# A change to a kernel

A Trainium2 kernel in Tile. Each change is traced through the code before it is run; then its result is given, and at the end why.

## The inputs

From the reference program:

~~~python
D_MODEL = 1024
BATCH = 1
SEQ = 1024
DEPTH = 2
D_INNER = 2 * D_MODEL
D_MLSTM = D_INNER // 2
D_RET = D_INNER - D_MLSTM
N_HEADS_MLSTM = 4
N_HEADS_RET = 4
HD_M = D_MLSTM // N_HEADS_MLSTM
HD_R = D_RET // N_HEADS_RET
CONV_K = 4
CHUNK = 64
EPS = 1e-6
ROPE_BASE = 10000.0
D_IN_PROJ = 5 * D_MLSTM + 2 * N_HEADS_MLSTM + 4 * D_RET
kernel_name = 'hybrid_mlstm_retention_parallel_heads'
_drawn_inputs = setup_inputs
def setup_inputs(seed: int = 0) -> dict:
    key = jax.random.key(seed)
    ks = jax.random.split(key, 16)
    f32 = jnp.float32
    x = jax.random.normal(ks[0], (BATCH, SEQ, D_MODEL), f32)
    c = jax.random.normal(ks[1], (BATCH, D_MODEL), f32)
    offset = jax.random.randint(ks[2], (BATCH, 1), 0, 4096, dtype=jnp.int32)
    positions = offset + jnp.arange(SEQ, dtype=jnp.int32)[None, :]
    w_ada = jax.random.normal(ks[3], (DEPTH, D_MODEL, 3 * D_MODEL), f32) * (0.5 * D_MODEL ** -0.5)
    b_ada = jax.random.normal(ks[4], (DEPTH, 3 * D_MODEL), f32) * 0.02
    norm_g = 1.0 + 0.02 * jax.random.normal(ks[5], (DEPTH, D_MODEL), f32)
    w_in = jax.random.normal(ks[6], (DEPTH, D_MODEL, D_IN_PROJ), f32) * (D_MODEL ** -0.5)
    conv_w = jax.random.normal(ks[7], (DEPTH, CONV_K, 2 * D_MLSTM), f32) * (CONV_K ** -0.5)
    conv_b = jax.random.normal(ks[8], (DEPTH, 2 * D_MLSTM), f32) * 0.02
    b_igate = jax.random.normal(ks[9], (DEPTH, N_HEADS_MLSTM), f32) * 0.1
    b_fgate = (jnp.linspace(3.0, 6.0, N_HEADS_MLSTM, dtype=f32)[None, :]
               + 0.1 * jax.random.normal(ks[10], (DEPTH, N_HEADS_MLSTM), f32))
    gn_m = 1.0 + 0.02 * jax.random.normal(ks[11], (DEPTH, D_MLSTM), f32)
    gn_r = 1.0 + 0.02 * jax.random.normal(ks[12], (DEPTH, D_RET), f32)
    w_out = jax.random.normal(ks[13], (DEPTH, D_INNER, D_MODEL), f32) * (D_INNER ** -0.5)
    final_g = 1.0 + 0.02 * jax.random.normal(ks[14], (D_MODEL,), f32)
    return {'x': x, 'c': c, 'positions': positions, 'w_ada': w_ada, 'b_ada': b_ada,
            'norm_g': norm_g, 'w_in': w_in, 'conv_w': conv_w, 'conv_b': conv_b,
            'b_igate': b_igate, 'b_fgate': b_fgate, 'gn_m': gn_m, 'gn_r': gn_r,
            'w_out': w_out, 'final_g': final_g}
def setup_inputs(seed=0):
    import zlib
    import numpy as np
    out = dict(_drawn_inputs(seed))
    spreads = {}
    factors = {'norm_g': 6.316,
     'conv_b': 64.0,
     'b_igate': 200.0,
     'gn_m': 22.254,
     'gn_r': 8.0,
     'final_g': 24.489}
    for name, (base, spread) in spreads.items():
        noise = np.random.default_rng([zlib.crc32(name.encode()), seed]).standard_normal(out[name].shape)
        drawn = base * np.exp(spread * noise) if base else spread * noise
        out[name] = __import__('jax').numpy.asarray(drawn.astype(out[name].dtype))
    for name, factor in factors.items():
        out[name] = (out[name] * factor).astype(out[name].dtype)
    return out
~~~

## The kernel

This version passes the check below. Parts that the changes do not touch are left out, as marked.

~~~python
import math
from contextlib import ExitStack
import numpy as np
import concourse.bass as bass
import concourse.tile as tile
from concourse import mybir
from concourse.masks import make_identity
from concourse._compat import with_exitstack
F32 = mybir.dt.float32
F32R = mybir.dt.float32r
I32 = mybir.dt.int32
AF = mybir.ActivationFunctionType
ALU = mybir.AluOpType
PSUM = bass.MemoryType.PSUM
DRAM = bass.MemoryType.DRAM
P = 128
D = 1024
T = 1024
DEPTH = 2
HD = 256
NH = 4
KT = D // P
HALF = 512
CH = 256
NCH = T // CH
EPS = 1e-6
OFF_MQ, OFF_MK, OFF_MV, OFF_MO, OFF_MZ, OFF_I = 0, 1024, 2048, 3072, 4096, 5120
OFF_RQ, OFF_RK, OFF_RV, OFF_RZ = 5128, 6152, 7176, 8200
MAG_Q = 1.5 * 2.0 ** 17
MAG_I = 1.5 * 2.0 ** 23
BIG = 1e30
WHOLE = (0, 3)
def place(t):
    return t % 2 if t // 2 in WHOLE else 0
def span(j):
    return CH if j in WHOLE else P
GAMMA = [1.0 - 2.0 ** (-5.0 - h) for h in range(NH)]
C_FREQ = 0
C_GS = 1
C_EPS = 9
N_CONST = 17
def shape_constants():
    c = np.zeros((P, N_CONST), np.float32)
    step = np.arange(128, dtype=np.float32) * (np.float32(1.0) / np.float32(127.0))
    c[:, C_FREQ] = np.float32(1.0) / (10000.0 ** step.astype(np.float64)).astype(np.float32)
    p = np.arange(P, dtype=np.float64)
    for h in range(NH):
        for tt in range(2):
            c[:, C_GS + 2 * h + tt] = GAMMA[h] ** (-(p + 128 * tt))
            c[:, C_EPS + 2 * h + tt] = EPS * 256.0 * GAMMA[h] ** (-2.0 * (p + 128 * tt))
    return c
def two_pi_split():
    c = 1.0 / (2.0 * math.pi)
    def top(v):
        m, e = math.frexp(v)
        return math.ldexp(round(m * 4096.0) / 4096.0, e)
    c1 = top(c)
    c2 = top(c - c1)
    return c1, c2, float(np.float32(c - c1 - c2))
@with_exitstack
def tile_hybrid_trunk(ctx, tc, x, xt, c, positions, w_ada, b_ada, norm_g, w_in, conv_w, conv_b,
                      b_igate, b_fgate, gn_m, gn_r, w_out, final_g, consts, out):
    nc = tc.nc
    V, A, G, PE, Q = nc.vector, nc.scalar, nc.gpsimd, nc.tensor, nc.sync
    x = x[0]
    out = out[0]
    cst = ctx.enter_context(tc.tile_pool(name="cst", bufs=1))
    big = ctx.enter_context(tc.tile_pool(name="big", bufs=62))
    wrk = ctx.enter_context(tc.tile_pool(name="wrk", bufs=2))
    dpool = ctx.enter_context(tc.tile_pool(name="dram", bufs=1, space=DRAM))
    pp = ctx.enter_context(tc.tile_pool(name="pp", bufs=4, space=PSUM))
    pa = ctx.enter_context(tc.tile_pool(name="pa", bufs=4, space=PSUM))
    uid = [0]
    def nm(s):
        uid[0] += 1
        return f"{s}_{uid[0]}"
    def bt(dt=F32, n=512):
        return big.tile([P, n], dt, tag="b", name=nm("b"))
    def wt(tag, n, bufs, dt=F32):
        return wrk.tile([P, n], dt, tag=tag, bufs=bufs, name=nm(tag))
    def ps_a():
        return pa.tile([P, 512], F32, tag="a", name=nm("pa"))
    def ps_p():
        return pp.tile([P, 512], F32, tag="p", name=nm("pp"))
    def f(ap):
        return ap.bitcast(F32)
    clock = [0]
    pending = []
    def launch(gen, delay=0):
        uid[0] += 1
        pending.append([clock[0] + delay, uid[0], gen])
    def tick():
        clock[0] += 1
        while True:
            due = [p for p in pending if p[0] <= clock[0]]
            if not due:
                return
            p = min(due, key=lambda q: (q[0], q[1]))
            try:
                p[0] = clock[0] + next(p[2])
            except StopIteration:
                pending.remove(p)
    def drain():
        while pending:
            tick()
    def run_units(gen):
        for _ in gen:
            tick()
    def mm3(o, lt, rt, start, stop):
        PE.matmul(o, lt[0], rt[0], start=start, stop=False)
        PE.matmul(o, lt[0], rt[1], start=False, stop=False)
        PE.matmul(o, lt[1], rt[0], start=False, stop=stop)
    ident = cst.tile([P, P], F32, tag="ident", name="ident")
    make_identity(nc, ident)
    ones = cst.tile([P, 1], F32, tag="ones", name="ones")
    V.memset(ones, 1.0)
    mhalf = cst.tile([P, 4], F32, tag="mhalf", name="mhalf")
    V.memset(mhalf, -0.5)
    rmask = cst.tile([P, 384], F32, tag="rmask", name="rmask")
    V.memset(rmask, 1.0)
    ones_r = cst.tile([P, P], F32R, tag="ones_r", name="ones_r")
# ... lines 122 to 124 left out
    kc = cst.tile([P, N_CONST], F32, tag="kc", name="kc")
    Q.dma_start(kc, consts)
    xdr = [dpool.tile([D, HALF], F32, name=f"xdr{i}") for i in range(2)]
    ndr = [[[dpool.tile([8, 32, HALF], F32, name=f"ndr{l}_{h}_{i}") for i in range(2)] for h in range(8)]
           for l in range(DEPTH)]
    gdr = [[[[dpool.tile([P, HALF], F32, name=f"gdr{l}_{h}_{m}_{i}") for i in range(2)] for m in range(2)]
            for h in range(8)] for l in range(DEPTH)]
    kdr = [[[dpool.tile([HD, HALF], F32, name=f"kdr{l}_{h}_{i}") for i in range(2)] for h in range(8)]
           for l in range(DEPTH)]
    mdr = [dpool.tile([NH, T], F32, name=f"mdr{l}") for l in range(DEPTH)]
    cols = [None, None]
    gsh = [cst.tile([P, 2, KT], F32, tag=f"gsh{l}", name=f"gsh{l}") for l in range(DEPTH)]
    def load_ada_rows(l):
        rows = wt("rows", P, 2)
        Q.dma_start(rows[0:8, :], norm_g[l].rearrange("(r c) -> r c", c=P))
        Q.dma_start(rows[8:32, :], b_ada[l].rearrange("(r c) -> r c", c=P))
        return rows
    def load_head_rows(l):
        rows = wt("rows", P, 2)
        Q.dma_start(rows[0:16, :], conv_b[l].rearrange("(r c) -> r c", c=P))
        Q.dma_start(rows[16:80, :], conv_w[l].rearrange("t (r c) -> (t r) c", c=P))
        Q.dma_start(rows[80:88, :], gn_m[l].rearrange("(r c) -> r c", c=P))
        Q.dma_start(rows[88:96, :], gn_r[l].rearrange("(r c) -> r c", c=P))
        bg = cst.tile([P, 1], F32, tag=f"bg{l}", name=f"bg{l}")
        Q.dma_start(bg[0:4, :], b_fgate[l].unsqueeze(1))
        Q.dma_start(bg[32:36, :], b_igate[l].unsqueeze(1))
        return rows, bg
    def ada_cols(l, rows):
        cl = cst.tile([P, P], F32, tag=f"cols{l}", name=f"cols{l}")
        bg = None
        pt = ps_a()
        PE.transpose(pt[:, 0:32], rows[0:32, :], ident[0:32, 0:32])
        V.tensor_copy(cl[:, 0:8], pt[:, 0:8])
        V.tensor_copy(cl[:, 104:128], pt[:, 8:32])
        cols[l] = (cl, bg)
    def head_cols(l, rb):
        rows, bg = rb
        cl = cols[l][0]
        pt = ps_a()
        PE.transpose(pt[:, 0:96], rows[0:96, :], ident[0:96, 0:96])
        V.tensor_copy(cl[:, 8:88], pt[:, 0:80])
        V.tensor_scalar(cl[:, 88:96], pt[:, 80:88], 0.25, None, ALU.mult)
        V.tensor_scalar(cl[:, 96:104], pt[:, 88:96], 0.5, None, ALU.mult)
        cols[l] = (cl, bg)
    def gn_col(l, h, ct):
        return cols[l][0][:, 88 + 2 * h + ct:89 + 2 * h + ct]
    cact = cst.tile([P, KT], F32, tag="cact", name="cact")
    cth = cst.tile([P, KT], F32, tag="cth", name="cth")
    def load_cact(crow):
        pt = ps_a()
        PE.transpose(pt[:, 0:8], crow[0:8, :], ident[0:8, 0:8])
        A.activation(cth, pt[:, 0:8], AF.Tanh, scale=0.5)
        V.scalar_tensor_tensor(cact, cth, 1.0, pt[:, 0:8], ALU.add, ALU.mult)
        V.tensor_scalar(cact, cact, 0.5, None, ALU.mult)
    def finish_gsh(l, k, n, psh, psc):
        cl = cols[l][0]
        V.tensor_tensor(gsh[l][:, 1, k:k + n], psh, cl[:, 104 + k:104 + k + n], ALU.add)
        t1 = wt("sm1", 4, 2)[:, 0:n]
        V.scalar_tensor_tensor(t1, psc, 1.0, cl[:, 112 + k:112 + k + n], ALU.add, ALU.add)
        V.tensor_tensor(gsh[l][:, 0, k:k + n], t1, cl[:, k:k + n], ALU.mult)
    def ada_load(l, g):
        raws = []
        for kk in range(KT):
            raw = bt()
            Q.dma_start(raw.rearrange("p (w c) -> p w c", w=2),
                        w_ada[l, kk * P:(kk + 1) * P].rearrange("p (w c) -> p w c", c=D)[:, 0:2, g * 256:(g + 1) * 256])
            raws.append(raw)
        return raws
    def ada_group(raws, acc, kks):
        for kk in kks:
            if kk == 0:
                V.tensor_scalar(acc, raws[0], cact[:, 0:1], None, ALU.mult)
            else:
                V.scalar_tensor_tensor(acc, raws[kk], cact[:, kk:kk + 1], acc, ALU.mult, ALU.add)
    def ada_sums(l, g, acc, pt):
        for which in range(2):
            for i in range(2):
                PE.matmul(pt[:, 4 * g + 2 * which + i:4 * g + 2 * which + i + 1],
                          acc[:, which * 256 + i * P:which * 256 + (i + 1) * P], ones, start=True, stop=True)
# ... lines 204 to 219 left out
        for half in range(2):
# ... lines 221 to 231 left out
    def gate_rows(l, res):
        for half in range(2):
            accs = []
            yield from ada_rows(l, 2 * D + half * 512, accs)
            brow = wt("th", 512, 5)
            Q.dma_start(brow[0:1, :], b_ada[l, 2 * D + half * 512:2 * D + (half + 1) * 512].unsqueeze(0))
            yield 1
            acc = accs[0]
            V.tensor_tensor(acc[0:1, :], acc[0:1, :], brow[0:1, :], ALU.add)
            yield 1
            a2 = (wt("wH", 512, 6, F32R), wt("wL", 512, 6, F32R))
            split_to(a2, acc)
            yield 2
            pt = ps_a()
            for i in range(2):
                PE.matmul(pt, ones_r, a2[i], start=i == 0, stop=i == 1)
            g = bt()
            V.tensor_copy(g, pt)
            res.append(g)
    def gate_cols(l, gcol):
        for half in range(2):
            accs = []
            yield from ada_rows(l, 2 * D + half * 512, accs)
            yield 2
            pt = ps_a()
            for i in range(4):
                PE.matmul(pt[:, i:i + 1], accs[0][:, i * P:(i + 1) * P], ones, start=True, stop=True)
            V.tensor_tensor(gcol[:, 4 * half:4 * half + 4], pt[:, 0:4],
                            cols[l][0][:, 120 + 4 * half:124 + 4 * half], ALU.add)
            yield 1
    def norm_scale(xt, sst, ccs=(0, 1), act_rows=(), rows=range(4)):
        for tt in rows:
            for cc in ccs:
                if tt in act_rows:
                    A.activation(xt[tt][cc], xt[tt][cc], AF.Copy, scale=sst[tt])
                else:
                    V.tensor_scalar(xt[tt][cc], xt[tt][cc], sst[tt], None, ALU.mult)
    def norm_transpose(xt, k):
        pt = ps_a()
        for tt in range(4):
            PE.transpose(pt[:, tt * P:(tt + 1) * P], xt[tt][k // 4][:, (k % 4) * P:(k % 4 + 1) * P], ident)
        return pt
    def norm_evac(l, pt, k, on_act=False):
        hf = wt("acc", 512, 4)
        if on_act:
            A.activation(hf, pt, AF.Identity, scale=gsh[l][:, 0, k:k + 1], bias=gsh[l][:, 1, k:k + 1])
        else:
            V.tensor_scalar(hf, pt, gsh[l][:, 0, k:k + 1], gsh[l][:, 1, k:k + 1], ALU.mult, ALU.add)
        return hf
    def load_w_raw(src, c0, n):
        kk = 512 // n
        raws = []
        for p in range(KT // kk):
            raw = wt("raw", 512, 4)
            Q.dma_start(raw.rearrange("p (a b) -> p a b", a=kk),
                        src[p * kk * P:(p + 1) * kk * P, c0:c0 + n].rearrange("(a p) b -> p a b", p=P))
            raws.append(raw)
            yield raw
    def split_w(raw, n, eng=G):
        wH, wL = wt("wH", 512, 6, F32R), wt("wL", 512, 6, F32R)
        split_to((wH, wL), raw, eng)
        return [(wH[:, a * n:(a + 1) * n], wL[:, a * n:(a + 1) * n]) for a in range(512 // n)]
    def load_w(src, c0, n):
        res = []
        for raw in load_w_raw(src, c0, n):
            res += split_w(raw, n)
        return res
    def half_block(pt, w, hT, half, k0, k1):
        for k in range(k0, k1):
            mm3(pt, w[k], hT[k][half], k == 0, k == KT - 1)
    def proj_units(w, hT, evac):
        for half in range(2):
            pt = ps_p()
            for k0 in (0, 4):
                half_block(pt, w, hT, half, k0, k0 + 4)
                if k0:
                    evac(half, pt)
                yield
    rdr = [[dpool.tile([P, HALF], F32, name=f"rdr{i}{j}") for i in range(2)] for j in range(2)]
    def rotary_tables():
        c1, c2, c3 = two_pi_split()
        tiles = [wt("g", 512, 6) for _ in range(3)]
        ang, turn, tmp, rnd, a1, pos = (t[:, i * CH:(i + 1) * CH] for t in tiles for i in range(2))
        a2 = ang
        for n in range(4):
            i, cs = n // 2, slice((n % 2) * CH, (n % 2 + 1) * CH)
            Q.dma_start(pos.bitcast(I32), positions[0:1, n * CH:(n + 1) * CH].to_broadcast([P, CH]))
            yield 2
            V.tensor_copy(ang, pos.bitcast(I32))
            V.tensor_scalar(ang, ang, kc[:, C_FREQ:C_FREQ + 1], None, ALU.mult)
            V.tensor_copy(a1.bitcast(F32R), ang)
            yield 1
            V.tensor_tensor(a2, ang, a1, ALU.subtract)
            V.tensor_scalar(turn, a1, c3, None, ALU.mult)
            yield 1
            V.scalar_tensor_tensor(turn, a2, c3, turn, ALU.mult, ALU.add)
            V.scalar_tensor_tensor(turn, a2, c2, turn, ALU.mult, ALU.add)
            yield 1
            for src, cc in ((a1, c2), (a2, c1), (a1, c1)):
                V.tensor_scalar(tmp, src, cc, None, ALU.mult)
                V.tensor_scalar(rnd, tmp, MAG_I, -MAG_I, ALU.add, ALU.add)
                yield 1
                V.tensor_tensor(tmp, tmp, rnd, ALU.subtract)
                V.tensor_tensor(turn, turn, tmp, ALU.add)
                yield 1
            parts = ((1, 0.0, tmp), (0, 0.25, a1))
            for which, sh, dst in parts:
                if sh:
                    V.tensor_scalar(turn, turn, sh, None, ALU.add)
                V.tensor_scalar(rnd, turn, MAG_I, -MAG_I, ALU.add, ALU.add)
                V.tensor_tensor(dst, turn, rnd, ALU.subtract)
                yield 1
                V.tensor_scalar(dst, dst, 0.49999994, -0.49999994, ALU.min, ALU.max)
            yield 2
            for which, sh, dst in parts:
                Q.dma_start(rdr[which][i][:, cs], dst)
            yield 2
    def v0_gates(l):
        gr = wt("wgr", KT * 8, 1)
        Q.dma_start(gr.rearrange("p (k g) -> p k g", k=KT),
                    w_in[l, :, OFF_I:OFF_I + 8].rearrange("(k p) g -> p k g", p=P))
        return gr
    def v0_raw(l, k):
        raw = wt("raw", 512, 4)[:, 0:HD]
        Q.dma_start(raw, w_in[l, k * P:(k + 1) * P, OFF_MV:OFF_MV + HD])
        return raw
    def v0_split(gr, raw, k):
        wH, wL = bt(F32R, HD + 8), bt(F32R, HD + 8)
        split_to((wH[:, HD:], wL[:, HD:]), gr[:, k * 8:(k + 1) * 8])
        split_to((wH[:, 0:HD], wL[:, 0:HD]), raw)
        return wH, wL
    def load_v0(l):
        gr = v0_gates(l)
        return [v0_split(gr, v0_raw(l, k), k) for k in range(KT)]
    def v0_units(l, w, hT, vraw, pgs):
        g8 = wt("g8", 8 * 36, 1)
        V.memset(g8, 0.0)
        for t in range(8):
# ... lines 370 to 373 left out
            for k in range(KT):
                hH, hL = hT[k][t // 4]
                mm3(pt[:, 0:HD + 8], (hH[:, ts], hL[:, ts]), w[k], k == 0, k == KT - 1)
            A.copy(vraw[t // 2][:, (t % 2) * HD:(t % 2 + 1) * HD], pt[:, 0:HD])
            V.tensor_copy(g8[:, 36 * t:36 * t + 4], pt[:, HD + 4:HD + 8])
            V.tensor_copy(g8[:, 36 * t + 32:36 * t + 36], pt[:, HD:HD + 4])
            yield
        for half in range(2):
            pg = ps_a()
            for i in range(4):
                t = half * 4 + i
                PE.transpose(pg[0:36, i * P:(i + 1) * P], g8[:, 36 * t:36 * t + 36], ident)
            pgs.append(pg)
    def gate_chain(l, pgs, gt):
        bg = cols[l][1]
        COL = wt("COL", 8 * 16, 1)
# ... lines 390 to 394 left out
        for half in range(2):
# ... lines 396 to 404 left out
        for half in range(2):
# ... lines 406 to 408 left out
        for half in range(2):
# ... lines 410 to 439 left out
        for half in range(2):
            T4 = T4s[half]
            pt = ps_a()
            for i in range(4):
                PE.transpose(pt[:, i * P:(i + 1) * P], T4[:, i * P:(i + 1) * P], ident)
            V.tensor_copy(C4[:, half * 4:(half + 1) * 4],
                          pt.rearrange("p (t k h) -> p t k h", t=4, k=4)[:, :, :, 0:4])
        ME = wt("ME", 32, 1)
# ... lines 448 to 474 left out
    def z_evac(res, m, store=None):
        def evac(half, pz):
            th = wt("th", 512, 5)
            A.activation(th, pz, AF.Tanh, scale=0.5)
            g = wt("g", 512, 6)
            V.scalar_tensor_tensor(g, th, 1.0, pz, ALU.add, ALU.mult)
            res[m][half] = g
            if store is not None:
                Q.dma_start(store[m][half], g)
        return evac
    def o_evac(res, m, store):
        def evac(half, po):
            th = wt("th", 512, 5)
            A.activation(th, po, AF.Tanh, scale=0.5)
            V.scalar_tensor_tensor(res[m][half], th, 1.0, res[m][half], ALU.add, ALU.mult)
            Q.dma_start(store[m][half], res[m][half])
        return evac
    def zcol(hg, m):
        return (OFF_MZ if hg < 4 else OFF_RZ) + (hg % 4) * HD + m * P
    def ocol(hg, m):
        return OFF_MO + hg * HD + m * P
    def gate_path(l, hg, hT, res, m0=0, m1=2, z0=True):
        for m in range(m0, m1):
            if m or z0:
                w = load_w(w_in[l], zcol(hg, m), P)
                yield from proj_units(w, hT, z_evac(res, m, None if hg < 4 else gdr[l][hg]))
            if hg < 4:
                w = load_w(w_in[l], ocol(hg, m), P)
                yield from proj_units(w, hT, o_evac(res, m, gdr[l][hg]))
    def v_path(l, hg, hT, gt, vs):
        h, ml = hg % 4, hg < 4
        w = load_w(w_in[l], (OFF_MV if ml else OFF_RV) + h * HD, HD)
        for half in range(2):
            for jj in range(2):
                j = half * 2 + jj
                pt = ps_p()
                for tt in range(2):
                    o = pt[:, tt * HD:(tt + 1) * HD]
                    ts = slice(jj * CH + tt * P, jj * CH + (tt + 1) * P)
                    for k in range(KT):
                        mm3(o, (hT[k][half][0][:, ts], hT[k][half][1][:, ts]), w[k], k == 0, k == KT - 1)
                    if tt == 0:
                        yield
                vs.append(v_split(hg, gt, pt, j))
                yield
    def v_split(hg, gt, src, j):
        h, ml = hg % 4, hg < 4
        vH, vL = bt(F32R, 516), bt(F32R, 516)
        vH3 = vH.rearrange("p (a b) -> p a b", a=2)
        vL3 = vL.rearrange("p (a b) -> p a b", a=2)
        for tt in range(2):
            o = src[:, tt * HD:(tt + 1) * HD]
            if ml:
                s = gt["eul4"][:, h, 2 * j + tt, 0:1]
            else:
                s = kc[:, C_GS + 2 * h + place(2 * j + tt):C_GS + 2 * h + place(2 * j + tt) + 1]
            A.activation(vH3[:, tt, 0:HD], o, AF.Copy, scale=s)
            V.scalar_tensor_tensor(vL3[:, tt, 0:HD], o, s, f(vH3[:, tt, 0:HD]), ALU.mult, ALU.subtract)
        if ml:
            for dst, src in ((vH3, gt["eH"]), (vL3, gt["eL"])):
                V.tensor_copy(dst[:, :, HD:HD + 2],
                              f(src.rearrange("p (h t o) -> p h t o", h=4, o=2)[:, h, 2 * j:2 * j + 2, :]))
        return vH3, vL3
    def v0_splits(gt, vraw, vs):
        for j in range(NCH):
            vs.append(v_split(0, gt, vraw[j], j))
            yield 1
    def split_to(dst, src, eng=G):
        A.copy(dst[0], src)
        eng.tensor_tensor(dst[1], src, f(dst[0]), ALU.subtract)
    def q_split(src, res, half):
        for jj in range(2):
            q2 = bt(F32R)
            split_to((q2[:, 0:CH], q2[:, CH:2 * CH]), src[:, jj * CH:(jj + 1) * CH])
            res[half * 2 + jj] = q2
    def conv_silu(l, hg, which, m, half, pt, halo):
# ... lines 551 to 565 left out
    def k_store(src, l, hg, m, half):
        zt = wt("th", 512, 5)
        n = HALF - half * CH
        a = n // P
        V.transpose(zt[:, 0:n].rearrange("p (b a c) -> p a b c", a=a, c=32),
                    src[:, 0:n].rearrange("p (a b c) -> p a b c", a=a, c=32))
        Q.dma_start(kdr[l][hg][half][m * P:(m + 1) * P, 0:n], zt[:, 0:n])
    def k_rows(l, hg, j, kt, gt):
        h, ml = hg % 4, hg < 4
        half = j // 2
        a = 2 if half else 4
# ... lines 577 to 584 left out
        kt[j] = (kH.rearrange("p (a b) -> p a b", a=2), kL.rearrange("p (a b) -> p a b", a=2))
        if ml:
            for tt in range(2):
                s = gt["we"][:, h, 2 * j + tt:2 * j + tt + 1]
# ... lines 589 to 597 left out
    def qk_ml(l, hg, which, hT, gt, kt, res):
        for m in range(2):
            w = load_w(w_in[l], (OFF_MK if which else OFF_MQ) + hg * HD + m * P, P)
            halo = wt("halo", 3, 2)
            def evac(half, pt):
                acc = conv_silu(l, hg, which, m, half, pt, halo)
                if not which:
                    q_split(acc, res[m], half)
                    return
                t2 = (bt(F32R), bt(F32R))
                split_to(t2, acc)
                res[m][half] = t2
                k_store(acc, l, hg, m, half)
                if m:
                    for j in ((0, 1), (2,))[half]:
                        launch(k_rows(l, hg, j, kt, gt), 1)
            yield from proj_units(w, hT, evac)
    def qk_ret(l, h, which, hT, kt, res, cosT, sinT):
        base = (OFF_RK if which else OFF_RQ) + h * HD
        su = []
        def evac0(half, p0):
            s, u = wt("acc", 512, 4), wt("acc", 512, 4)
            V.tensor_tensor(s, p0, cosT[half], ALU.mult)
            V.tensor_tensor(u, p0, sinT[half], ALU.mult)
            su.append((s, u))
        def evac1(half, p1):
# ... lines 624 to 629 left out
            for m, src in ((0, s), (1, u)):
# ... lines 631 to 633 left out
                t2 = (bt(F32R), bt(F32R))
                split_to(t2, src)
                res[m][half] = t2
                k_store(src, l, h + 4, m, half)
            if which:
                for j in ((0, 1), (2,))[half]:
                    launch(k_rows(l, h + 4, j, kt, None), 1)
        w = load_w(w_in[l], base, P)
        yield from proj_units(w, hT, evac0)
        w = load_w(w_in[l], base + P, P)
        yield from proj_units(w, hT, evac1)
    def load_rotary(rot):
        for which in range(2):
            for i in range(2):
                t = wt("dm", 512, 2) if which == 0 else wt("nd", 516, 1) if i == 0 else wt("kw", 512, 1)
                Q.dma_start(t[:, 0:HALF], rdr[which][i])
                A.activation(t[:, 0:HALF], t[:, 0:HALF], AF.Sin, scale=2.0 * math.pi)
                rot[which].append(t[:, 0:HALF])
    def attention(l, hg, gt, qT, kT, kt, vs, gp, rot):
        h, ml = hg % 4, hg < 4
        W = HD + 2 if ml else HD
        sds = [None] * NCH
        nrm = [None] * NCH
        st = {"state": None, "cf": None}
        dms = {}
        def dm_load(j):
            if ml and j < NCH:
                dm = dms[j] = wt("dm", 512, 2)[:, 0:384]
                Q.dma_start(dm[:, 0:256], mdr[l][h:h + 1, j * CH:(j + 1) * CH].to_broadcast([P, CH]))
                if j in WHOLE:
                    Q.dma_start(dm[:, 256:384], mdr[l][h:h + 1, j * CH + P:(j + 1) * CH].to_broadcast([P, P]))
        def dm_make(j):
            if ml and j < NCH:
                dm = dms[j]
                for tt, (a, b) in enumerate(((0, 256), (256, 384)) if j in WHOLE else ((0, 128), (128, 256))):
                    G.affine_select(dm[:, a:b], dm[:, a:b], [[1, b - a]], ALU.is_ge, BIG, base=0, channel_multiplier=-1)
                    A.activation(dm[:, a:b], dm[:, a:b], AF.Exp, scale=-1.0, bias=gt["C4"][:, 2 * j + tt, 0, h:h + 1])
        def diagonal(pd, j, tt):
            o = (j % 2) * CH + tt * P
            for dt in range(2):
                kk = kT[dt][j // 2]
                qd = qT[dt][j].rearrange("p (a b) -> p a b", a=2)[:, :, tt * P:(tt + 1) * P]
                for i in range(2):
                    PE.matmul(pd, kk[i][:, o:o + P], qd, start=dt == 0 and i == 0, stop=dt == 1 and i == 1)
        def scores(j):
            half, jo = j // 2, (j % 2) * CH
            dmat = dms.pop(j) if ml else rmask
            ps = ps_a()
            sd = wt("th", 512, 5)
            if j in WHOLE:
                pd = ps[:, CH:2 * CH].rearrange("p (a b) -> p a b", a=2)
                for dt in range(2):
                    kk, qq = kT[dt][half], qT[dt][j]
                    ks = slice(jo, jo + P)
                    mm3(ps[:, 0:CH], (kk[0][:, ks], kk[1][:, ks]), (qq[:, 0:CH], qq[:, CH:2 * CH]), dt == 0, dt == 1)
                diagonal(pd, j, 1)
                V.tensor_tensor(sd[:, 0:CH], ps[:, 0:CH], dmat[:, 0:CH], ALU.mult)
                V.tensor_tensor(sd[:, CH:2 * CH].rearrange("p (a b) -> p a b", a=2), pd,
                                dmat[:, CH:CH + P].unsqueeze(1).to_broadcast([P, 2, P]), ALU.mult)
                V.tensor_tensor(sd[:, CH:CH + P], sd[:, CH:CH + P], sd[:, CH + P:2 * CH], ALU.add)
                n = CH + P
            else:
                p4, s4 = (x.rearrange("p (t a b) -> p t a b", t=2, a=2) for x in (ps, sd))
                for tt in range(2):
                    diagonal(p4[:, tt], j, tt)
                m = dmat[:, 0:CH].rearrange("p (t b) -> p t b", t=2) if ml else dmat[:, CH:CH + P].unsqueeze(1)
                V.tensor_tensor(s4, p4, m.unsqueeze(2).to_broadcast([P, 2, 2, P]), ALU.mult)
                V.tensor_tensor(s4[:, :, 0], s4[:, :, 0], s4[:, :, 1], ALU.add)
                n = CH
            s2 = (wt("sH", 384, 2, F32R)[:, 0:n], wt("sL", 384, 2, F32R)[:, 0:n])
            if j in WHOLE:
                split_to(s2, sd[:, 0:n])
            else:
                split_to([x.rearrange("p (t b) -> p t b", t=2) for x in s2], s4[:, :, 0])
            sds[j] = s2
            dm_load(j + 2)
        def update(tiles):
            j, first = tiles[0] // 2, tiles[0] == 0
            if first:
                st["cf"] = wt("cf", 516, 1).rearrange("p (a b) -> p a b", a=2)
            cf = st["cf"]
            cH, cL = wt("cH", 516, 1, F32R), wt("cL", 516, 1, F32R)
            new = (cH.rearrange("p (a b) -> p a b", a=2), cL.rearrange("p (a b) -> p a b", a=2))
            kk = kt[j]
            for dt in range(2):
                pu = ps_a()
                for t in tiles:
                    tt = t % 2
                    mm3(pu[:, 0:W], (kk[0][:, tt, dt * P:(dt + 1) * P], kk[1][:, tt, dt * P:(dt + 1) * P]),
                        (vs[j][0][:, tt, 0:W], vs[j][1][:, tt, 0:W]), t == tiles[0], t == tiles[-1])
                if first:
                    A.copy(cf[:, dt, 0:W], pu[:, 0:W])
                else:
                    dec = gt["dc"][:, h, tiles[0] - 2:tiles[0] - 1] if ml else float(np.float32(GAMMA[h] ** P))
                    V.scalar_tensor_tensor(cf[:, dt, 0:W], cf[:, dt, 0:W], dec, pu[:, 0:W], ALU.mult, ALU.add)
            split_to((new[0][:, :, 0:W], new[1][:, :, 0:W]), cf[:, :, 0:W], V)
            st["state"] = new
        def values(j, tts):
            state = st["state"]
            sH, sL = sds[j]
            if tts[0] == 0:
                st["nd"] = wt("nd", 516, 1).rearrange("p (a b) -> p a b", a=2) if ml else None
                nrm[j] = wt("n", 512, 1).rearrange("p (a b) -> p a b", a=2)
            nd3 = st["nd"]
            src = {}
            for tt in tts:
                pi = None
                if j > 0:
                    pi = ps_a()
                    for dt in range(2):
                        qq = qT[dt][j]
                        mm3(pi[:, 0:W], (qq[:, tt * P:(tt + 1) * P], qq[:, CH + tt * P:CH + (tt + 1) * P]),
                            (state[0][:, dt, 0:W], state[1][:, dt, 0:W]), dt == 0, ml and dt == 1)
                    if ml:
                        A.activation(nd3[:, tt, 0:W], pi[:, 0:W], AF.Copy,
                                     scale=gt["wi"][:, h, 2 * j + tt - 2:2 * j + tt - 1])
                acc = not ml and j > 0
                po = pi if acc else ps_a()
                sources = [(tt, tt * P)]
                if j in WHOLE:
                    sources = [(si, 256 if si else tt * P) for si in range(tt + 1)]
                for n, (si, so) in enumerate(sources):
                    mm3(po[:, 0:W], (sH[:, so:so + P], sL[:, so:so + P]),
                        (vs[j][0][:, si, 0:W], vs[j][1][:, si, 0:W]), n == 0 and not acc, n == len(sources) - 1)
                if ml:
                    if j > 0:
                        V.tensor_tensor(nd3[:, tt, 0:W], po[:, 0:W], nd3[:, tt, 0:W], ALU.add)
                    else:
                        A.copy(nd3[:, tt, 0:W], po[:, 0:W])
                else:
                    src[tt] = po[:, 0:HD]
            if not ml:
                normalise(j, tts, src)
            elif tts[-1] == 1:
                normalise(j, (0, 1), [nd3[:, tt, 0:HD] for tt in range(2)])
        def normalise(j, tts, src):
# ... lines 770 to 776 left out
            rs = wt("rsd", 2, 2)[:, 0:n]
            if ml:
                den = st["nd"][:, :, HD]
                q = wt("qd", 2, 2)
# ... lines 781 to 796 left out
        def finish(j):
# ... lines 798 to 804 left out
            for tb in range(4):
                last = Q.dma_start(ndr[l][hg][half][:, :, tb * P:(tb + 1) * P].rearrange("b j t -> j b t"),
                                   st["z"][tb * 32:(tb + 1) * 32, :].rearrange("p (b t) -> p b t", b=8))
            if hg == 3 and j == NCH - 1:
                with tc.issue_after(last.ins):
                    load_rotary(rot)
        if ml:
            dm_load(0)
            dm_load(1)
# ... lines 814 to 839 left out
    class OutLoads:
        def __init__(self, l):
            self.l, self.yT, self.ready = l, [None] * 16, []
            self.todo = [(half, cc, k) for half in range(2) for cc in range(2) for k in range(16)]
        def stage(self, n=1):
            for half, cc, k in self.todo[:n]:
                raw = wt("raw", 512, 4)
                Q.dma_start(raw, w_out[self.l, k * P:(k + 1) * P, cc * 512:(cc + 1) * 512])
                wH, wL = wt("wH", 512, 6, F32R), wt("wL", 512, 6, F32R)
                split_to((wH, wL), raw, G if cc else V)
                if cc == 0:
                    hg, ct = k // 2, k % 2
                    yr, gr = wt("acc", 512, 4), wt("g", 512, 6)
                    Q.dma_start(yr, ndr[self.l][hg][half].rearrange("b j t -> (b j) t")[ct * P:(ct + 1) * P])
                    Q.dma_start(gr, gdr[self.l][hg][ct][half])
                    g4 = gr.rearrange("p (a b c) -> p a b c", a=4, c=32)
                    V.tensor_tensor(g4, yr.rearrange("p (b a c) -> p a b c", a=4, c=32), g4, ALU.mult)
                    y2 = (bt(F32R), bt(F32R))
                    gn = gn_col(self.l, hg, ct)
                    A.activation(y2[0], gr, AF.Copy, scale=gn)
                    V.scalar_tensor_tensor(y2[1], gr, gn, f(y2[0]), ALU.mult, ALU.subtract)
                    self.yT[k] = y2
                self.ready.append((self.yT[k], (wH, wL)))
            del self.todo[:n]
        def take(self):
            self.stage()
            return self.ready.pop(0)
    def out_units(l, half, cc, loads, evac, alone=0):
        banks = [ps_a() if cc else ps_p() for _ in range(4)]
        def product(k, piece, i):
            y, w = piece
            if l == 0:
                cs = slice(i * P, (i + 1) * P)
                mm3(banks[i], (w[0][:, cs], w[1][:, cs]), y, k == 0, k == 15)
            else:
                ts = slice(i * P, (i + 1) * P)
                mm3(banks[i], (y[0][:, ts], y[1][:, ts]), w, k == 0, k == 15)
        together = 16 - alone
        for k in range(together):
            piece = loads.take()
            for i in range(4):
                product(k, piece, i)
            yield
        pieces = [loads.take() for _ in range(alone)]
        for i in range(4):
            for k in range(together, 16):
                product(k, pieces[k - together], i)
            evac(half, cc, i, banks[i])
            if alone:
                yield
    def column_evac(gcol, xn, sq, keep):
        def evac(half, cc, i, bank):
            ct = cc * 4 + i
            xr = bt()
            Q.dma_start(xr, xt[ct * P:(ct + 1) * P, half * HALF:(half + 1) * HALF])
            V.scalar_tensor_tensor(xr, bank, gcol[:, ct:ct + 1], xr, ALU.mult, ALU.add)
            if ct == 0:
                A.activation(sq, xr, AF.Square)
            else:
                o = wt("th", 512, 5)
                A.activation(o, xr, AF.Square)
                (V if half and cc else G).tensor_tensor(sq, sq, o, ALU.add)
            xn[ct] = xr
            if cc == 0:
                keep(ct)
        return evac
    def keep_rows(half, xn):
        def keep(ct):
            z = wt("th", 512, 5)
            V.transpose(z.rearrange("p (b c) -> p b c", c=32), xn[ct].rearrange("p (b c) -> p b c", c=32))
            Q.dma_start(xdr[half][ct * P:(ct + 1) * P, :], z)
        return keep
    def row_evac(gb, xnew, ss, done=None):
        def evac(half, cc, tt, bank):
            xr = bt()
            src = xdr[half].rearrange("(g i) (b j) -> b i g j", i=32, j=32)[:, :, cc * 16:(cc + 1) * 16, :]
            for b in range(4):
                Q.dma_start(xr[b * 32:(b + 1) * 32, :].rearrange("i (g j) -> i g j", j=32), src[4 * tt + b])
            tmp = wt("th", 512, 5)
            V.tensor_tensor(tmp, bank, gb[cc], ALU.mult)
            V.tensor_tensor(xr, xr, tmp, ALU.add)
            A.activation(tmp, xr, AF.Square, accum_out=ss[:, tt, cc:cc + 1])
            xnew[tt][cc] = xr
            if done:
                done((tt,))
        return evac
    def new_ss():
        return cst.tile([P, 8], F32, tag="ss", bufs=2, name=nm("ss")).rearrange("p (a b) -> p a b", a=4)
    def row_rstd(ss, tag, rows=(0, 1, 2, 3)):
        n = len(rows)
        s = cst.tile([P, 4], F32, tag=tag, bufs=2, name=nm("s"))[:, 0:n]
        V.tensor_tensor(s, ss[:, rows[0]:rows[-1] + 1, 0], ss[:, rows[0]:rows[-1] + 1, 1], ALU.add)
        rs = cst.tile([P, 4], F32, tag=tag + "r", bufs=2, name=nm("rs"))
        V.tensor_scalar(s, s, 1.0 / D, EPS, ALU.mult, ALU.add)
        G.tensor_tensor(rs[:, 0:n], s, mhalf[:, 0:n], ALU.pow)
        return [rs[:, tt:tt + 1] for tt in range(n)]
    def norm_later(l, xn, sq, hT, half, keep, gaps):
        yield gaps[0]
        pt = ps_a()
        for i in range(4):
            PE.matmul(pt[:, i:i + 1], sq[:, i * P:(i + 1) * P], ones, start=True, stop=True)
        s = cst.tile([P, 4], F32, tag="nrm", bufs=2, name=nm("s"))
        rs = cst.tile([P, 4], F32, tag="nrmr", bufs=2, name=nm("rs"))
        V.tensor_scalar(s, pt[:, 0:4], 1.0 / D, EPS, ALU.mult, ALU.add)
        G.tensor_tensor(rs, s, mhalf, ALU.pow)
        dg = wt("g", 512, 6)
        V.tensor_tensor(dg.rearrange("p (a b) -> p a b", a=4), ident.unsqueeze(1).to_broadcast([P, 4, P]),
                        rs.unsqueeze(2).to_broadcast([P, 4, P]), ALU.mult)
        for ct in range(4, KT):
            keep(ct)
        yield gaps[1]
        pr = ps_a()
        PE.matmul(pr, f(ones_r), dg, start=True, stop=True)
        R = wt("g", 512, 6)
        A.copy(R, pr)
        for k in range(KT):
            gain, shift = gsh[l][:, 0, k:k + 1], gsh[l][:, 1, k:k + 1]
            hT[k][half] = (bt(F32R), bt(F32R))
            V.tensor_tensor(xn[k], xn[k], R, ALU.mult)
            A.activation(hT[k][half][0], xn[k], AF.Identity, scale=gain, bias=shift)
            A.activation(xn[k], xn[k], AF.Identity, scale=gain, bias=shift)
            G.tensor_tensor(hT[k][half][1], xn[k], f(hT[k][half][0]), ALU.subtract)
            yield gaps[2]
    def final_scale(xn, rs, tt, half, fg):
        row = half * 4 + tt
        for cc in range(2):
            if cc:
                V.scalar_tensor_tensor(xn[tt][cc], xn[tt][cc], rs, fg[1], ALU.mult, ALU.mult)
            else:
                A.activation(xn[tt][cc], xn[tt][cc], AF.Copy, scale=rs)
            Q.dma_start(out[row * P:(row + 1) * P, cc * 512:(cc + 1) * 512], xn[tt][cc])
    def final_rows(xn, ss, half, fg, rows):
        for tt in rows:
            s, rs = (cst.tile([P, 4], F32, tag=t, bufs=2, name=nm(t))[:, 0:1] for t in ("nrm", "nrmr"))
            V.tensor_scalar(s, ss[:, tt, 0:1], ss[:, tt, 1:2], EPS * D, ALU.add, ALU.add)
            G.tensor_tensor(rs, s, mhalf[:, 0:1], ALU.pow)
            final_scale(xn, rs, tt, half, fg)
    def final_later(xn, ss, half, fg):
        for tt in range(4):
            yield 2
            final_rows(xn, ss, half, fg, (tt,))
    def gains_later(xn, fg):
        for tt in range(4):
            yield 2
            V.tensor_tensor(xn[tt][0], xn[tt][0], fg[0], ALU.mult)
    manual = ctx.enter_context(tc.manual_schedule(engines={mybir.EngineType.PE}))
    startup = tc.manual_schedule()
    startup.__enter__()
    hT = [[None, None] for _ in range(KT)]
    def load_x(half):
        xt = [[bt() for _ in range(2)] for _ in range(4)]
        for tt in range(4):
            row = half * 4 + tt
            for cc in range(2):
                Q.dma_start(xt[tt][cc], x[row * P:(row + 1) * P, cc * 512:(cc + 1) * 512])
        return xt
    def squares(xt, ss, rows):
        for tt in rows:
            for cc in range(2):
                o = wt("th", 512, 5)
                if cc:
                    V.scalar_tensor_tensor(o, xt[tt][cc], 1.0, xt[tt][cc], ALU.mult, ALU.mult,
                                           accum_out=ss[:, tt, cc:cc + 1])
                else:
                    A.activation(o, xt[tt][cc], AF.Square, accum_out=ss[:, tt, cc:cc + 1])
    def w_raw(col, p):
        raw = bt()
        Q.dma_start(raw.rearrange("p (a b) -> p a b", a=4),
                    w_in[0, p * 512:(p + 1) * 512, col:col + P].rearrange("(a p) b -> p a b", p=P))
        return raw
# ... lines 1010 to 1031 left out
    for l in range(DEPTH):
# ... lines 1033 to 1042 left out
        def first(half, k):
            hH, hL = hT[k][half]
            for i, w in enumerate(wf):
                if k == 0:
                    pf[i][half] = ps_p() if i < 2 else ps_a()
                PE.matmul(pf[i][half], w[k][0], hH, start=k == 0, stop=False)
                PE.matmul(pf[i][half], w[k][1], hH, start=False, stop=False)
            for i, w in enumerate(wf):
                PE.matmul(pf[i][half], w[k][0], hL, start=False, stop=k == KT - 1)
        if l == 0:
            seq = [(half, k) for g in range(4) for half in range(2) for k in (2 * g, 2 * g + 1)]
# ... lines 1054 to 1059 left out
            for step in script.split():
# ... lines 1061 to 1080 left out
                elif what == "D":
                    warm = ps_a()
                    for i in range(n):
                        PE.matmul(warm[:, 0:256], rmask[:, 0:P], rmask[:, 0:256], start=True, stop=True)
                elif what == "P":
                    ada_sums(0, n, accs[n], pad)
# ... lines 1087 to 1121 left out
        for half in range(2):
# ... lines 1123 to 1126 left out
        run_units(v0_units(l, load_v0(l) if l else w0, hT, vraw, pgs))
        launch(gate_chain(l, pgs, gt), 1)
        if l == 0:
            ada_cols(1, load_ada_rows(1))
# ... lines 1131 to 1136 left out
        for hg in range(8):
            ml = hg < 4
            if hg == 0:
                rot = [[], []]
# ... lines 1141 to 1145 left out
            kT = [[None, None], [None, None]]
            qT = [[None] * NCH, [None] * NCH]
            if hg == 4:
                run_units(v_path(l, hg, hT, gt, vs))
            for which, res in ((0, qT), (1, kT)):
                if ml:
                    run_units(qk_ml(l, hg, which, hT, gt, kt, res))
                else:
                    run_units(qk_ret(l, hg % 4, which, hT, kt, res, *rot))
            if 0 < hg < 4:
                launch(attention(l, hg, gt, qT, kT, kt, vs, gp, rot), 4 if hg == 3 else 7)
            if hg not in (0, 4):
                run_units(v_path(l, hg, hT, gt, vs))
            if hg == 0:
                launch(v0_splits(gt, vraw, vs), 1)
            if hg == 0 or hg > 3:
                launch(attention(l, hg, gt, qT, kT, kt, vs, gp, rot), 2 if hg == 0 else 0)
            if hg == 7:
                loads = OutLoads(l)
                for _ in gate_path(l, hg, hT, gp, 1):
                    loads.stage()
                    tick()
            if hg == 1 and l == 0:
                launch(rotary_tables(), 0)
            if hg == 5:
                launch(gate_cols(l, gcol) if l == 0 else gate_rows(l, gb))
            if hg == 3 and l + 1 < DEPTH:
                launch(ada_columns_later(l + 1))
        nhT = [[None, None] for _ in range(KT)]
        if l == DEPTH - 1:
            fg = []
            for cc in range(2):
                t = bt()
                Q.dma_start(t, final_g[cc * 512:(cc + 1) * 512].unsqueeze(0).to_broadcast([P, 512]))
                V.tensor_scalar(t, t, math.sqrt(D), None, ALU.mult)
                fg.append(t)
        for half in range(2):
            if l < DEPTH - 1:
                xn, sq = [None] * KT, bt()
                keep = keep_rows(half, xn)
                evac = column_evac(gcol, xn, sq, keep)
                run_units(out_units(l, half, 0, loads, evac))
                run_units(out_units(l, half, 1, loads, evac, 2 if half else 0))
                launch(norm_later(l + 1, xn, sq, nhT, half, keep, (1, 2, 1) if half else (3, 3, 1)))
                continue
            xn = [[None, None] for _ in range(4)]
            ss = new_ss()
            run_units(out_units(l, half, 0, loads, row_evac(gb, xn, ss)))
            launch(gains_later(xn, fg))
            if half == 0:
                run_units(out_units(l, half, 1, loads, row_evac(gb, xn, ss)))
                launch(final_later(xn, ss, half, fg))
            else:
                last = row_evac(gb, xn, ss, lambda rows: final_rows(xn, ss, 1, fg, rows))
                run_units(out_units(l, half, 1, loads, last, 4))
        hT = nhT
_INS = ['x', 'xt', 'c', 'positions', 'w_ada', 'b_ada', 'norm_g', 'w_in', 'conv_w', 'conv_b', 'b_igate', 'b_fgate',
        'gn_m', 'gn_r', 'w_out', 'final_g']
_OUTS = [((1, T, D), 'float32')]
def kernel(**inputs):
    import numpy as _np
    import concourse.bacc as _bacc
    from concourse.bass_utils import run_bass_kernel_spmd as _run
    nc = _bacc.Bacc("TRN2", target_bir_lowering=False, num_devices=1, dynamic_dma_scratch_size=1024)
    arrays, args = {}, []
    for name in _INS:
        a = _np.ascontiguousarray(inputs['x'][0].T if name == 'xt' else inputs[name])
        arrays[f"in_{name}_dram"] = a
        args.append(nc.dram_tensor(f"in_{name}_dram", a.shape, mybir.dt.from_np(a.dtype), kind="ExternalInput").ap())
    a = shape_constants()
    arrays["in_consts_dram"] = a
    args.append(nc.dram_tensor("in_consts_dram", a.shape, mybir.dt.from_np(a.dtype), kind="ExternalInput").ap())
    for i, (shape, dtype) in enumerate(_OUTS):
        dt = mybir.dt.from_np(_np.dtype(dtype))
        args.append(nc.dram_tensor(f"out_{i}_dram", shape, dt, kind="ExternalOutput").ap())
    with tile.TileContext(nc) as tc:
# ... lines 1222 to 1226 left out
~~~

## The check

Each version is built for the chip and then run in the instruction-level simulator with its race detector on. The run must end, and the outputs must be finite and agree with the reference within bounds. A version can fail by a data race, a semaphore race, a deadlock, NaN or inf, wrong values, a read of memory that it has not written, or a refusal by the build. The simulator fills memory that was never written with NaN and refuses most reads of bytes that still belong to an earlier tile. Tile gives a tile its slot at its first write; tiles of one tag take their slots in the order in which the code first writes them, while other ready work may be reordered; a deadlock over slots is found when the kernel is built.

## Change 1, to the kernel above

~~~diff
--- before.py
+++ after.py
@@ -702,7 +702,7 @@
                 n = CH
             s2 = (wt("sH", 384, 2, F32R)[:, 0:n], wt("sL", 384, 2, F32R)[:, 0:n])
             if j in WHOLE:
-                split_to(s2, sd[:, 0:n])
+                split_to(s2, sd[:, 0:n], V if hg + j == 0 else G)
             else:
                 split_to([x.rearrange("p (t b) -> p t b", t=2) for x in s2], s4[:, :, 0])
             sds[j] = s2
@@ -740,10 +740,13 @@
                 pi = None
                 if j > 0:
                     pi = ps_a()
-                    for dt in range(2):
-                        qq = qT[dt][j]
-                        mm3(pi[:, 0:W], (qq[:, tt * P:(tt + 1) * P], qq[:, CH + tt * P:CH + (tt + 1) * P]),
-                            (state[0][:, dt, 0:W], state[1][:, dt, 0:W]), dt == 0, ml and dt == 1)
+                    for part in range(2):
+                        for dt in range(2):
+                            qq = qT[dt][j]
+                            for i in range(2 - part):
+                                PE.matmul(pi[:, 0:W], qq[:, i * CH + tt * P:i * CH + (tt + 1) * P],
+                                          state[part][:, dt, 0:W], start=part + dt + i == 0,
+                                          stop=ml and part + dt == 2)
                     if ml:
                         A.activation(nd3[:, tt, 0:W], pi[:, 0:W], AF.Copy,
                                      scale=gt["wi"][:, h, 2 * j + tt - 2:2 * j + tt - 1])
@@ -952,6 +955,7 @@
         PE.matmul(pr, f(ones_r), dg, start=True, stop=True)
         R = wt("g", 512, 6)
         A.copy(R, pr)
+        yield gaps[2]
         for k in range(KT):
             gain, shift = gsh[l][:, 0, k:k + 1], gsh[l][:, 1, k:k + 1]
             hT[k][half] = (bt(F32R), bt(F32R))
@@ -959,7 +963,7 @@
             A.activation(hT[k][half][0], xn[k], AF.Identity, scale=gain, bias=shift)
             A.activation(xn[k], xn[k], AF.Identity, scale=gain, bias=shift)
             G.tensor_tensor(hT[k][half][1], xn[k], f(hT[k][half][0]), ALU.subtract)
-            yield gaps[2]
+            yield 1
     def final_scale(xn, rs, tt, half, fg):
         row = half * 4 + tt
         for cc in range(2):
@@ -1166,7 +1170,7 @@
                     loads.stage()
                     tick()
             if hg == 1 and l == 0:
-                launch(rotary_tables(), 0)
+                launch(rotary_tables(), 14)
             if hg == 5:
                 launch(gate_cols(l, gcol) if l == 0 else gate_rows(l, gb))
             if hg == 3 and l + 1 < DEPTH:
@@ -1186,7 +1190,7 @@
                 evac = column_evac(gcol, xn, sq, keep)
                 run_units(out_units(l, half, 0, loads, evac))
                 run_units(out_units(l, half, 1, loads, evac, 2 if half else 0))
-                launch(norm_later(l + 1, xn, sq, nhT, half, keep, (1, 2, 1) if half else (3, 3, 1)))
+                launch(norm_later(l + 1, xn, sq, nhT, half, keep, (1, 2, 0) if half else (3, 3, 11)))
                 continue
             xn = [[None, None] for _ in range(4)]
             ss = new_ss()
~~~

### Trace

1. The hunks in order.
 - `scores`: the low part of the split for a WHOLE chunk goes to V when `hg + j == 0`, else G. Tags sH and sL, source `sd` (tag th).
 - `values`: six matmuls per `pi` bank (tag a) are reordered, with new `start` and `stop` expressions.
 - `norm_later`: `yield gaps[2]` is placed after `A.copy(R, pr)`, and the loop over k now yields 1. Tags g (R) and b (hT pairs).
 - `rotary_tables` is launched with delay 14 instead of 0. Three g tiles and the DRAM tiles rdr.
 - The gaps passed to `norm_later` become (1, 2, 0) for half 1 and (3, 3, 11) for half 0.

2. `split_to(s2, sd[:, 0:n], V if hg + j == 0 else G)`. It is true only at hg = 0, j = 0, once per layer; j = 0 is in WHOLE, so n = 384. The call runs `A.copy(dst[0], src)` and then `V.tensor_tensor(dst[1], src, f(dst[0]), SUBTRACT)`. Is this legal on V? All operands are fp32 or float32r in SBUF starting at partition 0, and `update` already performs the same form with `split_to(..., cf[:, :, 0:W], V)`. The read of `dst[0]` after ACT is a tile dependency, and Tile generates its wait. Both outputs are fully written over n columns, and the readers use `so + P` ≤ 384. Closed.

3. `values` loop by hand. part 0: dt 0 has i = 0, 1; dt 1 has i = 0, 1. part 1: `range(1)`, so dt 0 i 0 and dt 1 i 0. That gives six products: qH·sH, qL·sH for each dt, then qH·sL for each dt. `mm3` gave qH·sH, qH·sL, qL·sH for each dt, the same set.
 - Slices: i = 1, tt = 1 gives `qq[:, 384:512]`, which equals the old `CH + tt*P : CH + (tt+1)*P`. i = 0 gives 0:128 or 128:256.
 - `start=part + dt + i == 0` is true only on the first. Could another trip also be 0? All three terms are non-negative, so no.
 - `stop=ml and part + dt == 2` is true only at part 1, dt 1, the last. For retention it is never true, and `po = pi` continues with `n == 0 and not acc` False, stopping at the last source.
 The Trainium skill's PSUM page says a matmul without the first flag adds where the bits are set. One group with one opening matmul over columns 0:W satisfies this; only the fp32 rounding order changes.

4. `norm_later`, half 1 with (1, 2, 0). Is `yield 0` a hang in `tick`? `p[0] = clock[0] + 0` makes the entry due again in the same tick; `next` then executes k = 0 and yields 1. The loop makes progress.
 Ticks after launch: 1, then 2 (sums), then 4 (pr, R, and k = 0), k = 7 at 11. The old gaps (1, 2, 1) also gave k = 0 at 4 and k = 7 at 11. Hence `hT[k][1]` becomes available to layer 1 at the same ticks as before.

5. Half 0 with (3, 3, 11). Ticks: 1, 4 (sums), 7 (pr and R), 18 (k = 0), 25 (k = 7), end at 26. Does it finish before layer 1 reads `hT[k][0]`? Half 1 of the output runs 16 units for cc 0, then with alone = 2 gives 14 + 4 = 18, so 34 ticks. All eight pairs exist by tick 25, and `hT = nhT` follows. No None is read.

6. PSUM in that stretch. cc 1 of half 1 takes four `ps_a` banks from about tick 16. `pt` and `pr` are still taken at ticks 4 and 7, during cc 0, which uses `ps_p`. The k loop takes no bank. The added wait therefore holds no bank: `A.copy(R, pr)` comes before it.

7. Slots of tag g: R now lives from tick 7 to tick 25. `OutLoads.stage` writes one g per k only for cc 0. Four items were staged during the hg 7 `gate_path` (m = 1, four units), so half 1's cc 0 loads end at about unit 12, leaving about five g tiles after R. Could a later gr wait for R, and R for it? R's readers are `V.tensor_tensor(xn[k], xn[k], R)`, in place, needing no new slot and no gr. They can run once xn's earlier readers are done. So there is no cycle even if a gr has to wait for R.

8. Slots of tag b (62). At tick 16: 32 for half 1's yT, 8 for xn of half 0, 4 for xn of half 1, 1 for sq, that is 45. During ticks 18 to 25 each k adds two hT tiles and frees one xn: at most 32 + 16 + 4 + 1 = 53, with one or two xn still in hand. The last evacuations, ticks 31 to 34, bring at most 57, the same bound as before the change. The first-write order also has no loop: the hT writes depend on xn, R and the gain and shift columns in `gsh`, and PE uses these hT tiles only in layer 1. The unseen lines of ada_columns_later may add b tiles, but the change does not raise the peak of the counted ones.

9. `rotary_tables` with delay 14. Let c be the clock at launch, after hg 1's `v_path`. Per n the yields before the stores are 2+1+1+1+6+2+2 = 15, and one more 2 follows: 17. The last stores into rdr are issued at c + 14 + 51 + 15 = c + 80. When is `load_rotary` written? It is in hg 3's `finish` at j = 3, in the attention launched after hg 3's q and k.
 - hg 2: gate 16 units, q and k 16, v 8 = 40. hg 3 up to the attention launch: 32, so c + 72; with delay 4 the attention starts at c + 76. The `gate_path` call lies in omitted lines; its 16 units follow from its definition.
 - `values(3, ...)` reads `vs[3]`, appended in unit 8 of hg 3's `v_path`, whose tick is c + 80. Could `finish(3)` precede the stores? Not before c + 80, and at equal due times the smaller uid, rotary's, goes first. An attention working through four chunks from c + 76 comes later still.
 The attention's yield count is left out; its finish time does not depend on the rotary delay, so `qk_ret` finds rot filled as before.

10. Rotary's three g tiles. They now span c + 14 to c + 80 instead of c + 1 to c + 67. Do they starve `z_evac`? It holds two g tiles per m until the o store: 3 + 2 = 5, leaving one of six. The window covers hg 3's gate units once and only the tail of hg 2's. Stores end at c + 80, before hg 4's gate, so overlap shrinks. The rdr tiles are DRAM pool tiles, and Tile orders the loads after the stores traced earlier.

11. Weighing. Steps 2 to 4 preserve values and flags; steps 5 to 8 keep hT, banks and slots within bounds. The riskiest access is `load_rotary` reading rdr after the late stores; what closes it is that the attention starts at c + 76 and has four chunks to work through before `finish(3)`, which takes it past c + 80, when the last stores are issued. The expectation is a pass, with residual doubt from the omitted attention and gate call lines.

Verdict before the run: it passes the check (chance of passing: 88 in 100).

### Result

The version passed the check. It also gave the right result on a Trainium2 chip.

## Why change 1 passed

A near version deadlocked:

~~~text
DeadlockException: Deadlock detected!
Tile pa_2432_12152 (needed by I-12153, InstMatmult from kernel.py::955) is waiting for a slot of tag 'a' of pool 'pa' (bufs=4); all of that tag's slots are held by pa_2425_12130, pa_2426_12131, pa_2427_12132, pa_2428_12133.
Tile wH_2447_12212 (needed by I-12214, InstTensorCopy from kernel.py::543) is waiting for a slot of tag 'wH' of pool 'wrk' (bufs=6); all of that tag's slots are held by wH_2398_12021, wH_2401_12039, wH_2412_12080, wH_2430_12136, wH_2437_12164, wH_2442_12188.
[cut]
~~~

From that version to this one:

~~~diff
--- before.py
+++ after.py
@@ -956,4 +956,5 @@
         R = wt("g", 512, 6)
         A.copy(R, pr)
+        yield gaps[2]
         for k in range(KT):
             gain, shift = gsh[l][:, 0, k:k + 1], gsh[l][:, 1, k:k + 1]
@@ -963,5 +964,5 @@
             A.activation(xn[k], xn[k], AF.Identity, scale=gain, bias=shift)
             G.tensor_tensor(hT[k][half][1], xn[k], f(hT[k][half][0]), ALU.subtract)
-            yield gaps[2]
+            yield 1
     def final_scale(xn, rs, tt, half, fg):
         row = half * 4 + tt
@@ -1190,5 +1191,5 @@
                 run_units(out_units(l, half, 0, loads, evac))
                 run_units(out_units(l, half, 1, loads, evac, 2 if half else 0))
-                launch(norm_later(l + 1, xn, sq, nhT, half, keep, (1, 2, 1) if half else (14, 2, 1)))
+                launch(norm_later(l + 1, xn, sq, nhT, half, keep, (1, 2, 0) if half else (3, 3, 11)))
                 continue
             xn = [[None, None] for _ in range(4)]
~~~

The place most easily broken is the PSUM tag `a` of `norm_later` for half 0. It runs while half 1 of the output product is issued, and that product's second stage takes all four `pa` slots through `banks = [ps_a() if cc else ps_p() for _ in range(4)]`, holding them until `evac`.

The deciding rule comes from the code and the message. `pa` has `bufs=4`, and PE is under `manual_schedule`, so a PE instruction waiting for a slot holds back the later PE products that would free one.

With (14, 2, 1), the sums come at tick 15 and `pr` at tick 17. The first stage spans 16 ticks, so `pr` falls after the four banks' k = 0 products. The message shows this: the matmul needing `pa_2432_12152`, which is `PE.matmul(pr, ...)`, waits while `pa_2425_12130` to `pa_2428_12133`, four consecutive tiles, likely those banks, hold every slot. The `wH` wait is likely a consequence: PE consumes no more weight pieces.

With (3, 3, 11), `pt` comes at tick 4 and `pr` at tick 7, while the first stage uses `ps_p`. The long wait, the added `yield gaps[2]`, stands after `A.copy(R, pr)`, so it holds no bank. In the kernel before the change, (3, 3, 1) also put `pr` at tick 7.

The trace in hindsight. The forecast was right. Step 6 decided it: `pt` and `pr` are taken at ticks 4 and 7, before the second stage takes its four banks, and the long wait follows the copy out of `pr`. Step 11 ranked the `rdr` reads as riskier; the near version shows that the bank tick was the tighter place. Steps 9 and 10 rested on the left-out `gate_path` call and attention yields, and step 8 on the unseen `ada_columns_later`. The pass settles those doubts for this version: the build found no slot cycle, and the simulator and the chip gave right values.

To carry over. When delays in a generator interleaved with a manually ordered PE stream change, recount the tick of each PSUM tile's first write against the tick at which another stage takes every slot of that tag. Check also that a lengthened wait stands after the PSUM tile has been copied out.
